# A change to a kernel

A Trainium2 kernel in raw Bass. Each change is traced through the code before it is run; then its result is given, and at the end why.

## The inputs

From the reference program:

~~~python
D_MODEL = 1024
BATCH = 1
SEQ = 512
DEPTH = 2
GRID_W = 64
CTX_LEN = 256
N_MIXERS = 4
Q_BLOCK = 128
ROPE_THETA = 10000.0
NORM_EPS = 1e-6
CONV_WIDTH = 31
CONV_PAD = CONV_WIDTH // 2
GQA_HEADS = 16
GQA_KV_HEADS = 4
GQA_GROUP = GQA_HEADS // GQA_KV_HEADS
GQA_HEAD_DIM = D_MODEL // GQA_HEADS
POOL_WINDOWS = (2, 4, 8, 16)
POOL_GROUP = D_MODEL // len(POOL_WINDOWS)
MLA_HEADS = 16
MLA_NOPE = 64
MLA_ROPE = 32
MLA_V = 64
MLA_QK = MLA_NOPE + MLA_ROPE
MLA_Q_LORA = 768
MLA_KV_LORA = 256
D_FF = 4 * D_MODEL
N_CONV = (DEPTH + 3) // N_MIXERS
N_GQA = (DEPTH + 2) // N_MIXERS
N_POOL = (DEPTH + 1) // N_MIXERS
N_MLA = DEPTH // N_MIXERS
DEPTH_2 = 1
EPS = 1e-6
CHUNK = 128
GM_GROUPS = 8
GM_GROUP_DIM = 64
GM_WIDTH = GM_GROUPS * GM_GROUP_DIM
WINDOW = 128
Q_HEADS = 8
KV_HEADS = 2
Q_PER_KV = Q_HEADS // KV_HEADS
HEAD_DIM = 64
ATTN_WIDTH = Q_HEADS * HEAD_DIM
KV_WIDTH = KV_HEADS * HEAD_DIM
REL_BUCKETS = 32
REL_MAX_EXACT = REL_BUCKETS // 2
REL_MAX_DIST = 128
TOP_K = 2
def setup_inputs(seed=0):
    out = dict(first_inputs(seed))
    for name, value in second_inputs(seed + 1).items():
        if name != "x":
            out[name + "_2"] = value
    return out
def setup_inputs(seed=0):
    import zlib
    import numpy as np
    out = dict(_drawn_inputs(seed))
    spreads = {}
    factors = {'ctx': 2.958,
     'norm1_g': 3.973,
     'conv_b_dw': 4.95,
     'conv_ln_g': 2.813,
     'conv_ln_b': 4.475,
     'gqa_q_norm': 8.0,
     'gqa_k_norm': 8.0,
     'attn_norm_g_2': 3.785,
     'gm_v_norm_g_2': 6.774,
     'gm_b_spatial_2': 4.823,
     'attn_sinks_2': 45.508,
     'ffn_norm_g_2': 3.121,
     'router_group_b_2': 4.605,
     'router_expert_b_2': 21.621}
    for name, (base, spread) in spreads.items():
        noise = np.random.default_rng([zlib.crc32(name.encode()), seed]).standard_normal(out[name].shape)
        drawn = base * np.exp(spread * noise) if base else spread * noise
        out[name] = __import__('jax').numpy.asarray(drawn.astype(out[name].dtype))
    for name, factor in factors.items():
        out[name] = (out[name] * factor).astype(out[name].dtype)
    return out
~~~

## The kernel

This version passes the check below. Parts that the changes do not touch are left out, as marked.

~~~python
from contextlib import ExitStack, contextmanager
import numpy as np
import concourse.bass as bass
from concourse import mybir
F32 = mybir.dt.float32
F32R = mybir.dt.float32r
I32 = mybir.dt.int32
U32 = mybir.dt.uint32
ALU = mybir.AluOpType
ACT = mybir.ActivationFunctionType
AX = mybir.AxisListType
P = 128
D = 1024
KT = D // P
CTX, LAT = 256, 512
# ... lines 16 to 18 left out
TAPS = 31
PAD = TAPS // 2
# ... lines 21 to 38 left out
SHIFTS = 4
TAP_BLOCKS = (3, 3, 3, 3, 3, 3, 4, 6)
GATE_AT = (16, 10, 10, 10, 10, 10, 10)
SUMS_AT = (18, 15, 15, 15, 15, 15, 13, 6)
CHUNKS_OF_TILE = ((4, 5), (6, 7), (8, 9), (10, 11), (12, 13), (14, 15), (16, 17), (18, 19, 20, 21))
LAST_CHUNKS = CHUNKS_OF_TILE[-1]
# ... lines 45 to 107 left out
    def at(self, key, more=0):
# ... lines 109 to 118 left out
        per = {k: v for k, v in per.items() if k in self.counts}
# ... lines 120 to 132 left out
def _build(nc, ctx, A, out):
    place = [16512]
    def region(nbytes):
        at = place[0]
# ... lines 137 to 147 left out
    S = Sems()
# ... lines 149 to 190 left out
    upb = [sb(f"upb{b}", [P, PAD + CTX + PAD + LAT + PAD], at=h_at + (3072, 13056)[b]) for b in range(2)]
    csum = [sb(f"csum{b}", [P, CTX + PAD + LAT], at=h_at + 6400 + 3200 * b) for b in range(2)]
    taps = [sb(f"taps{b}", [P, 32], at=h_at + 12800 + 128 * b) for b in range(2)]
    tap_rows = [sb(f"tap_rows{b}", [P, max(TAP_BLOCKS[b::2]), P], at=h_at + 16384 + 2048 * b) for b in range(2)]
    shifted = sb("shifted", [P, 4, PAD + CTX + PAD + LAT + 6], at=e_at)
# ... lines 196 to 232 left out
    rel_line = sb("rel_line", [8, 3 * P], at=u_at + 13856)
    bs_rows = sb("bs_rows", [8, P], at=u_at + 15392)
    group = sb("group", [8, 4 * P], at=u_at + 15904)
    gm_hi = sb("gm_hi", [P, 4, LAT], F32R, u_at + 8192)
    gm_lo = sb("gm_lo", [P, 4, LAT], F32R, u_at)
    gm_tmp = sb("gm_tmp", [P, LAT], at=e_at + 12288)
    mh = sb("mh", [P, KT, LAT], F32R, u_at)
    ml = sb("ml", [P, KT, LAT], F32R, e_at)
    expert_pair = [sb(f"expert_pair{r}", [P, 2 * D], at=ah_at + 8192 * r) for r in range(E_SLOTS // 2)]
    expert_in = [expert_pair[r // 2][:, r % 2 * D:r % 2 * D + D] for r in range(E_SLOTS)]
    expert_lo = [sb(f"expert_lo{r}", [P, D], F32R, ah_at + 4096 * r) for r in range(E_SLOTS)]
    expert_hi = [sb(f"expert_hi{b}", [P, D], F32R, e_at + 4096 * b) for b in range(E_HIGHS)]
    ht = sb("ht", [P, NB_L, D], at=raw_at)
    fgain = sb("fgain", [P, D], at=whi_at)
    hn = sb("hn", [P, NB_L, D], at=h_at)
    xg = sb("xg", [P, D], at=h_at + 16384)
    xgt_hi = sb("xgt_hi", [P, KT, P], F32R, h_at + 20480)
    xgt_lo = sb("xgt_lo", [P, KT, P], F32R, h_at + 43008)
    gate_s = sb("gate_s", [P, E_FF], at=h_at + 24576)
    hidt = sb("hidt", [P, E_FF], at=h_at + 26624)
    hidT_hi = sb("hidT_hi", [P, 4, P], F32R, h_at + 28672)
    hidT_lo = sb("hidT_lo", [P, 4, P], F32R, h_at + 47104)
    hidT = sb("hidT", [P, 4, P], at=h_at + 28672)
    yo = sb("yo", [P, D], at=h_at + 30720)
    yg = sb("yg", [P, KT, LAT], at=h_at + 16384)
    rw = sb("rw", [P, KT, 140], at=h_at + 43008)
    rb = sb("rb", [P, 20], at=h_at + 35456)
    ramp = sb("ramp", [P, 256], at=h_at + 32768)
    lg = sb("lg", [P, 4, 20], at=h_at + 35840)
    rt = sb("rt", [P, 24, 64], at=h_at + 36160)
    pos_i = sb("pos_i", [P, 8], U32, h_at + 42304)
    idx_all = sb("idx_all", [P, LIST], I32, h_at + 42336)
    idx1 = sb("idx1", [P, 1], U32, h_at + 42464)
    meta = sb("meta", [P, 32], I32, h_at + 42496)
    wk = sb("wk", [P, 2, NB_L], at=h_at + 42752)
    fin_s = sb("fin_s", [P, 8], at=h_at + 42784)
    both = sb("both", [P, 144], at=u_at + 16384)
    more_of = [sb(f"more_of{n}", [P, 24], at=u_at + 16960 + 96 * n) for n in range(3)]
    slot_pos = sb("slot_pos", [P, 8], at=u_at + 17248)
    slot_row = sb("slot_row", [P, 8], at=u_at + 17280)
    slot_block = sb("slot_block", [P, 8], at=u_at + 17312)
    reached = sb("reached", [P, 8, LIST + 1], at=u_at + 1024)
    token_ids = sb("token_ids", [P, NB_L * LIST], at=u_at + 6720)
    block_ids = sb("block_ids", [P, 8, LIST], at=u_at + 1824)
    row_hot = [sb(f"row_hot{n}", [P, P], at=u_at + 2624 + 512 * n) for n in range(8)]
    ga = [sb(f"ga{n}", [P, D], at=ah_at + 4096 * (4 + n)) for n in range(8)]
    osum = [ga[2 * n] for n in range(NB_L)]
    last_diag = [sb(f"last_diag{n}", [P, P], at=u_at + 8192 + 512 * n) for n in range(8)]
    last_rows = sb("last_rows", [P, NB_L, P], at=u_at + 12288)
    third_lo = [sb(f"third_lo{n}", [P, D], F32R, at) for n, at in enumerate((e_at + 12288, h_at))]
    head_hi = [[sb(f"head_hi{m}_{n}", [P, D], F32R, h_at + at + 4096 * n) for n in range(2)]
               for m, at in enumerate((16384, 4096))]
    head_lo = [[sb(f"head_lo{m}_{n}", [P, D], F32R, h_at + at + 4096 * n) for n in range(2)]
               for m, at in enumerate((36864, 24576))]
    def pb(name):
# ... lines 288 to 293 stand in the diff
    AFFINE = [(0, 0, 0), (1, 1, 24), (2, 2, 48), (3, 3, 72)]
    FULL = [(0, CTX, 1), (CTX, TOK, 0)]
    LATENT = [(CTX, TOK, 0)]
    EARLY = {n: (0, CTX, 1) if n < 3 else (CTX, 2 * CTX, 0) for n in range(1, 5)}
    LATE = {n: (CTX, TOK, 0) if n < 3 else (2 * CTX, TOK, 0) for n in range(1, 5)}
    SPLIT_SLOTS = 3
    FIRST_SPLIT = {1: 5, 2: 2, 3: 5, 4: 2}
    LATE_TAKES = {1: (1, 8, 8), 2: (0, 1, 5, 8, 8, 8), 3: (0, 4, 7), 4: (-1, 0, 1, 3, 5, 7)}
    SUM_STEP = {1: 3, 2: 3, 3: 6, 4: 6}
    SPREAD_STEP = {1: 6, 2: 6, 3: 10, 4: 10}
    def token_cols(bank, c0=0):
        return bank[:, CTX + c0:CTX + TOK]
    def slots(e, n, one, units=1, steps=0):
        def slot(i):
            one(i)
            e.n["g"] += 1
            e.n["q"] += 1
        turns = n // RING
        if turns > 1 and n % RING == 0:
            with e.loop(turns, g=RING, q=RING, u=RING * units, c=RING * steps) as i:
                for j in range(RING):
                    slot(i * RING + j)
        else:
            turns = 0
        for j in range(turns * RING, n):
            slot(j)
    def split_only(e, n, one):
        def four(count):
            for _ in range(count):
                one()
                e.n["g"] += 1
                e.n["q"] += 1
        with e.loop(n // RING, g=RING, q=RING) as i:
            four(RING)
        four(n % RING)
    qk_list = []
    for n in range(2):
        qk_list += [(kf[:, n, CTX:TOK], 0, LAT), (kf[:, n, 0:CTX], LAT, CTX)]
    qk_list += [(qf[:, n, :], 0, LAT) for n in range(KT)]
    turned_units = [n for n in range(QK_UNITS) if qk_list[n][1] == 0]
    other_units = [n for n in range(QK_UNITS) if qk_list[n][1]]
    scale_order = [0, 4, 1, 3, 5, 2, 6, 7, 8, 9, 10, 11]
    def root_columns(n, block):
        at = 20 * block + 2 * turned_units.index(n) if n in turned_units else 80 + 4 * block + 2 * other_units.index(n)
        return slice(at, at + 2)
    def root_place(n):
        width = qk_list[n][2]
        bank, at = {0: (pbk, 0), 1: (pbk, 512), 4: (pa, 512), 3: (pbk, 768)}.get(
            n, (pbk, 512 * (scale_order.index(n) % 2)))
        return bank[:, at:at + width]
    def of_product(n):
        return {0: [0, 1], 1: [2, 3], 4: [4, 5], 5: [6, 7], 8: [8, 9], 9: [10, 11]}.get(n, [])
    def q_place(n, second):
        rows = slice(HD * (n % 4 // 2), HD * (n % 4 // 2) + HD)
        return rows, n // 4 * 4 + 2 * (n % 2) + second
# ... lines 349 to 361 left out
    def feed_forward(e, up, down, up_steps=0, beside=None, head=None, tail=None):
# ... lines 363 to 373 left out
        at("after the first chunk")
# ... lines 375 to 387 left out
    wide = CTX + PAD + LAT
    def tap_sources(i):
        return ((taps[i % 2][:, 0:TAP_SPLIT], cols[:, C_TAP_A:C_TAP_A + 8 * TAP_SPLIT], column(i)),
                (taps[i % 2][:, TAP_SPLIT:TAP_SPLIT + SHIFTS], cols[:, C_MORE_TAPS:C_MORE_TAPS + 8 * SHIFTS], column(i)))
    def by_vector(i):
        return TAPS - SHIFTS * TAP_BLOCKS[i]
    def stacked_taps(first, i):
        at = {11: C_VEC + 88 + 4 * i, 7: C_VEC + 120}.get(first, 384 + 8 * (first - TAP_SPLIT) + 4 * i)
# ... lines 396 to 398 left out
    def early_place(n):
        return {1: (0, 16), 2: (1, 16), LAST_CHUNKS[1]: (0, 32), LAST_CHUNKS[2]: (1, 32)}.get(n)
    ring_chunks = [n for n in range(24) if early_place(n) is None]
    def mod_load(e, n):
        c = chunk_at(n)
        if early_place(n):
            at, _ = early_place(n)
            if n == LAST_CHUNKS[1]:
                e.eng.wait_ge(S["acc_ready"], NB_C + NB_L + 2 * KT)
            e.eng.dma_start(mod_early[at][:, :, :],
                            A["w_mod"][c // 12, :, c % 12 * 512:c % 12 * 512 + 512].rearrange("(k p) n -> p k n", p=P)
                            ).then_inc(S[f"mod_early_in{at}"], 16)
            return
        turn = ring_chunks.index(n)
        for r in range(4):
            if turn:
                e.eng.wait_ge(S["mod_used"], 4 * ring_chunks[turn - 1] + r + 1)
            e.eng.dma_start(mod_raw[r][:, :, :],
                            A["w_mod"][c // 12, 256 * r:256 * r + 256, c % 12 * 512:c % 12 * 512 + 512].rearrange(
                                "(k p) n -> p k n", p=P)).then_inc(S[f"mod_in{r}"], 16)
# ... lines 419 to 438 left out
        at = CTX if n < 3 else 0
# ... lines 440 to 470 left out
    def run_group(e, group, first=None, last=None):
        keys = [g[0] for g in group]
        ins = None
        for n, (key, o, w, m) in enumerate(group):
            ins = e.eng.matmul(o, w, m, start=keys.index(key) == n,
                               stop=len(keys) - 1 - keys[::-1].index(key) == n)
            if n == 0 and first:
                ins.then_inc(S[first], 1)
        if last:
            ins.then_inc(S[last], 1)
    def product(e, act_hi, act_lo, segs, k=KT, shift=0, out0=CTX, first="split_started", weights=None):
        h, l = weights or (whi[e.n["q"] % 2], wlo[e.n["q"] % 2])
        e.eng.wait_ge(S["lo_ready"], e.at("q", 1))
        wide = D // k
        for j in range(KT // k):
            bank = acc[e.n["u"] % 2]
            group = []
            for t in range(k):
                c = t * wide + j * P
# ... lines 490 to 493 left out
            run_group(e, group, first if j == 0 else None, "acc_ready")
# ... lines 495 to 573 left out
    def column(i):
        return bass.ds(i, 1)
    def tile_of(ap, i, *rest):
        return ap[(slice(None), bass.ds(i, 1)) + rest].rearrange("p a t -> p (a t)")
    def late_rows(n, count):
        at = 512 + 8 * (n - LAST_CHUNKS[0])
        return (acc[0] if n in LAST_CHUNKS else pbk)[:, at:at + 8 * count]
# ... lines 581 to 606 left out
    def split_norm_act(e, n, k_root, affine=None, following=0):
        first, q = e.n["u"], e.n["q"]
# ... lines 609 to 613 left out
        def square_late(i):
            e.eng.wait_ge(S["acc_free"], first + late_unit(n, i) + 3)
# ... lines 616 to 628 left out
        for i in range(KT):
            e.eng.wait_ge(S["acc_free"], first + early_unit(n, i) + 3)
# ... lines 631 to 652 left out
        e.n["u"] = first + 2 * (KT - FIRST_SPLIT[n])
# ... lines 654 to 745 left out
    def split_norm_dve(e, n, stats, k_spread, operand, take_part, affine=None, gain=None):
        first = FIRST_SPLIT[n]
# ... lines 748 to 763 left out
        def takes_late(step):
            for i in range(first, KT):
                if LATE_TAKES[n][i - first] == step:
                    take_part(i, LATE[n], late_cols(n, take_unit(e)))
        for i in range(first, KT):
# ... lines 769 to 787 left out
            by_root(i, LATE[n], "x_scaled")
        for i in range(KT):
            low(i, LATE[n], "ah_ready", operand, "al_ready")
            if i + 3 < KT:
                by_root(i + 3, LATE[n], "x_scaled")
    FIRST = (None, 0)
    def count_of(i, each, more):
        loop, ahead = i
        return ahead * each + more if loop is None else loop * each + (ahead * each + more)
    def next_to(i, more):
        return (i[0], i[1] + more)
    def weights_done(i, s):
        return s + 1 if i is FIRST else count_of(i, E_SLOTS, s - 3)
    def split_number(i, s):
        return s if i is FIRST else count_of(i, E_SPLITS, s - SPLIT_DOWN)
    def high_buffer(i, s):
        return expert_hi[(s if i is FIRST else 8 + s) % E_HIGHS]
    def row_banks(n):
        bank = (pa, pbk, None, pa, pbk, None, pa, pbk)[n]
        return (acc[0][:, 512:1024], acc[1][:, 512:1024]) if bank is None else (bank[:, 0:512], bank[:, 512:1024])
    def last_bank(b):
        return (acc[0], pa, acc[1], pbk)[b]
    def expert_load(e, ex, s, last=False):
        if s < 8 and not last:
            src = A["expert_w_gate_2" if s < 4 else "expert_w_up_2"][0, ex].rearrange("e (p k) n -> p (e k n)", k=KT)
        else:
            src = A["expert_w_down_2"][0, ex].rearrange("e (p k) n -> p (e k n)", k=4)
        e.eng.dma_start(expert_pair[s // 2][:, :], src[:, s % 4 * D:s % 4 * D + 2 * D]
                        ).then_inc(S[f"expert_in{s // 2}"], 16)
    def expert_high(e, i, s, n):
        e.eng.wait_ge(S[f"expert_in{s // 2}"], count_of(i, 16, 16 if s < 8 else 0))
        if i is not FIRST or n >= E_HIGHS:
            e.eng.wait_ge(S["weights_used"], weights_done(i, n - E_HIGHS))
        e.eng.activation(high_buffer(i, n)[:, :], expert_in[s][:, :], ACT.Copy).then_inc(S["expert_hi"], 1)
    def expert_low(e, i, s, n):
        e.eng.wait_ge(S["expert_hi"], split_number(i, n) + 1)
        e.eng.tensor_tensor(expert_lo[s][:, :], expert_in[s][:, :], high_buffer(i, n)[:, :].bitcast(F32), ALU.subtract
                            ).then_inc(S["expert_lo"], 1)
    U_TOTAL = 6 + 16 + 8 + 96 + 12 + 8 + 96 + 28 + 16 + 8 + 2 * (3 + 3) + 2 * 6 + 2 + 3
    ctx.enter_context(nc.allow_non_contiguous_dma(reason="short rows of constants"))
    block = ctx.enter_context(nc.Block())
    @block.sync
    def _(sp):
        e = Program(sp, counts="gq")
        sp.dma_start(xin[:, 0:NB_C, :], A["ctx"][0].rearrange("(b p) d -> p b d", p=P)).then_inc(S["ctx_in"], 16)
        sp.dma_start(xin[:, NB_C:, :], A["x"][0].rearrange("(b p) d -> p b d", p=P)).then_inc(S["x_in"], 16)
        pw1, pw2 = A["conv_w_pw1"][0], A["conv_w_pw2"][0]
        def load_pw(q):
            r = q % RING
            if q >= RING:
                sp.wait_ge(S["lo_ready"], q + 1 - RING)
            if q < 2 * KT:
                at = q // 2 * P + q % 2 * D
                src = pw1[:, at:at + P]
            else:
# ... lines 843 to 848 stand in the diff
            load_pw(q)
        mod_load(e, 2)
        mod_load(e, 3)
# ... lines 852 to 862 stand in the diff
        mod_load(e, 23)
        load_pw(22)
        load_pw(23)
        e.n["g"] = e.n["q"] = 3 * KT
        def load_ff(layer, beside=None):
            up = A["w_ff1"][layer]
            down = A["w_ff2"][layer]
            feed_forward(
                e, lambda c, j, b: load_slot(e, up[:, bass.ds(c * 512 + j * P, P)], KT),
                lambda c, j, b: load_slot(e, down[bass.ds(c * 512, 512), j * 256:j * 256 + 256], 4), beside=beside)
        load_ff(0)
        for i in (8, 9, 0, 1, 2, 3, 4, 5, 6, 7, 10, 11):
            load_slot(e, A["gqa_w_qkv"][0][:, i * P:i * P + P], KT)
            e.n["g"] += 1
            e.n["q"] += 1
        slots(e, KT, lambda i: load_slot(e, A["gqa_w_o"][0][:, bass.ds(i * P, P)], KT))
        def prepare_loads():
            operand_done(e, 5)
            sp.wait_ge(S["prepared"], 5)
            for dst, src in ((rel[0:BUCKETS, :], A["rel_bias_2"]), (one_hot[:, :], A["one_hot"]),
                             (ws_in[:, :, :], A["gm_w_spatial_2"][0].rearrange("g t s -> t g s")),
                             (bs_rows[:, :], A["gm_b_spatial_2"][0]), (group[:, :], A["group"])):
                sp.dma_start(dst, src).then_inc(S["prep_in"], 16)
        def prepare_line():
            sp.wait_ge(S["tables_ready"], 1)
            sp.dma_start(rel_t.ap(), rel_line[:, :]).then_inc(S["prep_in"], 16)
            sp.wait_ge(S["prep_in"], 80 + 16)
            sp.dma_start(bias_rev[:, :, :], bass.AP(rel_t, 0, [[1, P], [3 * P, 8], [1, 2 * P]])).then_inc(S["prep_in"], 16)
        load_ff(1, {"after the first chunk": prepare_loads, "after the last up": prepare_line})
        sp.dma_start(gvn[:, :], A["gm_v_norm_g_2"].to_broadcast([P, LAT])).then_inc(S["gains_in"], 16)
        sp.dma_start(sinks[:, :], A["attn_sinks_2"].to_broadcast([P, 8])).then_inc(S["gains_in"], 16)
        w_in = A["w_in_2"][0]
        slots(e, 4, lambda i: load_slot(e, w_in[:, i * P:i * P + P], KT))
        slots(e, 4, lambda i: load_slot(e, w_in[256 * i:256 * i + 256, 512:1024], 2))
        slots(e, 22, lambda i: load_slot(e, w_in[:, bass.ds(i * P + 1024, P)], KT))
        for w in ("w_proj_a_2", "w_proj_b_2"):
            for s in range(4):
                load_slot(e, A[w][0][:, s * 256:s * 256 + 256], 4)
                e.n["g"] += 1
                e.n["q"] += 1
        sp.wait_ge(S["heads2_taken"], 2 + 8)
        sp.wait_ge(S["prepared"], 6)
        sp.dma_start(rw[:, :, 60:64], A["router_group_w_2"][0].rearrange("(k p) n -> p k n", p=P)).then_inc(S["route_in"], 16)
        for g in range(4):
            sp.dma_start(rw[:, :, 64 + 4 * g:68 + 4 * g],
                         A["router_expert_w_2"][0, g].rearrange("(k p) n -> p k n", p=P)).then_inc(S["route_in"], 16)
        sp.dma_start(rb[:, 0:4], A["router_group_b_2"].to_broadcast([P, 4])).then_inc(S["route_in"], 16)
        sp.dma_start(rb[:, 4:20], A["router_expert_b_2"].rearrange("l g e -> l (g e)").to_broadcast([P, 16])
                     ).then_inc(S["route_in"], 16)
        sp.dma_start(ramp[:, :], A["ramp"]).then_inc(S["route_in"], 16)
        slots(e, KT, lambda i: load_slot(e, A["w_out_2"][0][:, bass.ds(i * P, P)], KT))
        sp.wait_ge(S["acc_ready"], U_TOTAL - KT)
        for s in range(0, E_SLOTS, 2):
            expert_load(e, slice(0, 1), s)
        sp.wait_ge(S["acc_ready"], U_TOTAL)
        sp.dma_start(fgain[:, :], A["final_norm_g_2"].rearrange("(a d) -> a d", a=1).to_broadcast([P, D])
                     ).then_inc(S["gains_in"], 16)
        for b in range(NB_L):
            sp.wait_ge(S["hn_ready"], b + 1)
            sp.dma_start(hn_d[b * P:b * P + P, :], hn[:, b, :]).then_inc(S["hn_out"], 16)
        for s in range(0, 8, 2):
            sp.wait_ge(S["weights_used"], s + 2)
            expert_load(e, slice(1, 2), s)
        sp.wait_ge(S["meta_ready"], 1)
        more = sp.value_load(meta[0:1, LIST:LIST + 1], min_val=N_EXP - 2, max_val=SLOTS_MAX - 2)
        def expert_of(i):
            return bass.ds(sp.value_load(meta[0:1, bass.ds(count_of(i, 1, 0), 1)], min_val=0, max_val=N_EXP - 1), 1)
        def load_parts(i, parts):
            ex = expert_of(i)
            for s in parts:
                sp.wait_ge(S["weights_used"], weights_done(next_to(i, -1 if s < 8 else 0), s + 1))
                expert_load(e, ex, s)
        with sp.Fori(0, more) as i:
# ... lines 936 to 938 left out
        for s in range(0, 4, 2):
            sp.wait_ge(S["weights_used"], weights_done((more, 1), s + 1))
            expert_load(e, ex, s, last=True)
        for b in range(NB_L):
            sp.wait_ge(S["final_ready"], b + 1)
            sp.dma_start(out[0, b * P:b * P + P, :], osum[b][:, :]).then_inc(S["stored"], 16)
        sp.wait_ge(S["stored"], 16 * NB_L)
    @block.scalar
    def _(act):
        e = Program(act, S["act_chain"])
        vectors = [("norm1_g", 2), ("norm2_g", 2), ("conv_b_dw", 1), ("conv_ln_g", 1), ("conv_ln_b", 1),
                   ("c", 1), ("c_ctx", 1), ("attn_norm_g_2", 1), ("ffn_norm_g_2", 1)]
        act.dma_start(mats[:, M_ID, :], A["mats"][M_ID]).then_inc(S["mats_in"], 16)
        dw = A["conv_w_dw"][0].rearrange("t (c p) -> (t c) p", p=P)
        act.dma_start(vec_rows[0:96, 0, :], A["b_mod"].rearrange("l (m p) -> (l m) p", p=P)).then_inc(S["consts_in"], 16)
        act.dma_start(vec_rows[96:128, 0, :], dw[120:152, :]).then_inc(S["consts_in"], 16)
        row = 0
        for name, count in vectors:
            src = A[name].rearrange("(c p) -> c p", p=P) if name == "c_ctx" else \
                A[name].rearrange("l (c p) -> (l c) p", p=P)
            act.dma_start(vec_rows[row:row + 8 * count, 1, :], src).then_inc(S["consts_in"], 16)
            row += 8 * count
        act.dma_start(vec_rows[0:120, 2, :], dw[0:120, :]).then_inc(S["consts_in"], 16)
        def rows_of_taps(row, n, first, tiles):
            count = 4 * len(tiles)
            act.dma_start(vec_rows[row:row + count, n, :].rearrange("m (s c) -> m s c", s=SHIFTS),
                          A["conv_w_dw"][0][first:first + SHIFTS, P * tiles[0]:P * tiles[-1] + P].rearrange(
                              "s (m c) -> m s c", c=32)).then_inc(S["consts_in"], 16)
        for b in range(4):
            rows_of_taps(32 * b, 3, TAP_SPLIT + SHIFTS * b, range(KT))
        rows_of_taps(88, 1, 11, range(KT))
        rows_of_taps(120, 1, 7, (KT - 1,))
        act.wait_ge(S["cols_ready"], 1)
        act.wait_ge(S["prepared"], 1)
        for v, c in enumerate((V_C, V_CC)):
            act.activation(silu_c[:, :, v], cols[:, C_VEC + 8 * c:C_VEC + 8 * c + 8], ACT.Silu
                           ).then_inc(S["silu_ready"], 1)
        def copy_row(n, bank):
            act.wait_ge(S["mod_used"], n * 4 + 4)
            act.activation(mod_row[n % 2][:, :], bank, ACT.Copy).then_inc(S["mod_copied"], 1)
        def first_rows():
            for n in range(2):
                copy_row(n, acc[0][:, 512 * n:512 * n + 512])
            split_first(e, split_high)
            split_first(e, split_high)
        def shift_rows():
            act.dma_start(mats[:, M_MEAN:, :], A["mats"][M_MEAN:].rearrange("n p q -> p n q")).then_inc(S["late_in"], 16)
            act.dma_start(rope[:, :, :], A["rope"].rearrange("n p t -> p n t")).then_inc(S["late_in"], 16)
            for n, name in enumerate(("gqa_q_norm", "gqa_k_norm")):
                for h in range(2):
                    act.dma_start(qk_gain[HD * h:HD * h + HD, n:n + 1],
                                  A[name].rearrange("l (d o) -> (l d) o", o=1)).then_inc(S["late_in"], 16)
            for n in (2, 3):
                copy_row(n, acc[1][:, 512 * (n - 2):512 * (n - 2) + 512])
            act.wait_ge(S["mod_added"], 4)
        e.n["u"] += NB_C + NB_L
        u0 = e.n["u"]
        norm_act(e, 0, 0, FULL, 1, first_rows, AFFINE[0], shift_rows)
        def take_taps(i):
            if i >= 2:
                act.wait_ge(S["cv_ready"], i - 1)
            for dst, src, at in tap_sources(i):
# ... lines 1001 to 1016 stand in the diff
            if i:
                act.wait_ge(S["glu_done"], i)
            act.activation(sig[:, :], token_cols(acc[1]), ACT.Sigmoid).then_inc(S["sig_ready"], 1)
            chunks = CHUNKS_OF_TILE[i]
# ... lines 1021 to 1035 stand in the diff
        def high(*_):
            split_high(e)
        def early():
            split_first(e, split_high)
        with e.loop(KT) as i:
            act.wait_ge(S["centred"], i + 1)
            act.activation(tile_of(sq, i, slice(0, TOK)), tile_of(cv, i, slice(0, TOK)), ACT.Square
                           ).then_inc(S["ln_sq_ready"], 1)
        early()
        root(e, 2, token_stat[:, 0:TOK // P])
        early()
        for i in range(KT):
            act.wait_ge(S["ln_ready"], i + 1)
            lb, lgain = C_VEC + 8 * V_LB + i, C_VEC + 8 * V_LG + i
            e.step(act.activation(y[:, i, :], cv[:, i, :], ACT.Silu, bias=cols[:, lb:lb + 1],
                                  scale=cols[:, lgain:lgain + 1]))
            act.activation(ah[:, i, :], y[:, i, :], ACT.Copy).then_inc(S["ah_ready"], 1)
        copy_row(22, pbk[:, 0:512])
        split_first(e, high)
        copy_row(23, pa[:, 0:512])
        for _ in range(KT - 3 - SPLIT_SLOTS):
            split_first(e, high)
        e.n["u"] += KT - SPLIT_SLOTS
        split_norm_act(e, 1, 3, AFFINE[1], following=2)
        def high_ff():
            u0 = e.n["u"]
            split_only(e, 64 - 2 * SPLIT_SLOTS - 2, high)
            e.n["u"] = u0 + SPLIT_SLOTS + 96 - 2 * SPLIT_SLOTS
        high_ff()
        split_norm_act(e, 2, 4, AFFINE[2])
        act.dma_start(head_pick[:, :], A["head_pick"]).then_inc(S["late_in"], 16)
        act.dma_start(head_spread[:, :, :], A["head_spread"]).then_inc(S["late_in"], 16)
        e.n["u"] += 2
        u0 = e.n["u"]
        def take_q(n):
            rows, t = q_place(n - 2, 1)
            act.wait_ge(S["acc_ready"], u0 + n + 1)
            act.activation(qf[rows, t, :], acc[(u0 + n) % 2][HD:P, 512:1024], ACT.Copy).then_inc(S["q_second"], 1)
        def take_v(j):
            act.wait_ge(S["acc_ready"], u0 + 10 + j + 1)
            act.activation(v_rows[j][:, :], token_cols(acc[(u0 + j) % 2]), ACT.Copy).then_inc(S["v_out"], 1)
        for slot in range(2, 14):
            if 3 <= slot < 12:
                high()
                e.n["g"] += 1
                e.n["q"] += 1
            if 4 <= slot < 12:
                take_q(slot - 2)
            for n in of_product(slot - 2):
                src, _, width = qk_list[n]
                act.wait_ge(S["acc_free"], u0 + slot - 2 + 3)
                if n >= 4:
                    act.wait_ge(S["q_second"], slot - 3)
                    act.wait_ge(S["qk_summed"], n - 3)
                act.activation(qk_square[n % 4][:, 0:width], src, ACT.Square).then_inc(S["qk_squared"], 1)
# ... lines 1091 to 1223 left out
        def out_rows(i):
            act.wait_ge(S["yo_act"], count_of(i, 1, 1))
            act.wait_ge(S["yo_dve"], count_of(i, 1, 1))
            act.dma_start(yo_d[bass.ds(count_of(i, P, 0), P), :], yo[:, :]).then_inc(S["yo_out"], 16)
# ... lines 1228 to 1281 left out
    def _(pool):
# ... lines 1283 to 1293 left out
        def place_taps(i):
            if i >= 2:
                pool.wait_ge(S["conv_summed"], i - 1)
            for j in range(TAP_BLOCKS[i]):
                ins = pool.tensor_tensor(tap_rows[i % 2][:, j, :].rearrange("p (g c) -> p g c", g=4),
                                         mod_pick[:, :].unsqueeze(1).to_broadcast([P, 4, 32]),
                                         stacked_taps(by_vector(i) + SHIFTS * j, i).unsqueeze(2).to_broadcast([P, 4, 32]),
# ... lines 1301 to 1344 left out
        slots(e, KT, low, units=0)
# ... lines 1346 to 1357 left out
        def gather(i):
# ... lines 1359 to 1363 left out
            pool.indirect_dma_start(
                out=xg[:, :], out_offset=None, in_=hn_d,
                in_offset=bass.IndirectOffsetOnAxis(ap=idx1[:, 0:1], axis=0)).then_inc(S["xg_in"], 16)
# ... lines 1367 to 1376 left out
        for n in range(NB_L):
            for k in range(2):
                pool.indirect_dma_start(
                    out=ga[2 * n + k][:, :], out_offset=None, in_=yo_d,
                    in_offset=bass.IndirectOffsetOnAxis(ap=pos_i[:, k * NB_L + n:k * NB_L + n + 1], axis=0)
                ).then_inc(S[f"rows_in{n}"], 16)
    @block.vector
    def _(dve):
# ... lines 1385 to 1388 left out
        for b in range(2):
            ins = dve.memset(upb[b][:, :], 0.0)
# ... lines 1391 to 1411 left out
        def modulation(n0, n, turned):
            dve.wait_ge(S["mod_turned"], n0 + n)
            m0 = 4 * chunk_at(n0)
            return TT(mod[:, m0:m0 + 4 * n, :], turned.rearrange("p (n v) -> p n v", v=2),
                      cols[:, m0:m0 + 4 * n].unsqueeze(2).to_broadcast([P, 4 * n, 2]), ALU.add
                      ).then_inc(S["mod_added"], n)
# ... lines 1418 to 1422 left out
        dve.wait_ge(S["mod_added"], 2)
        e.step(scales(0, 0, 1, V_N1))
        def shifts():
            modulation(2, 2, pbk[:, 512:528])
            dve.wait_ge(S["mod_added"], 4)
        norm_dve(e, 0, 1, FULL, 1, 0, AFFINE[0], beside=shifts)
        def gated(i):
            bank = take_unit(e)
            dve.wait_ge(S["sig_ready"], i + 1)
            TT(upb[i % 2][:, PAD:PAD + CTX], bank[:, CTX:2 * CTX], sig[:, 0:CTX], ALU.mult)
            TT(upb[i % 2][:, 2 * PAD + CTX:2 * PAD + TOK], bank[:, 2 * CTX:], sig[:, CTX:TOK], ALU.mult
               ).then_inc(S["glu_done"], 1)
            dve.wait_ge(S["glu_done"], i + 1)
            dve.sem_inc(S["acc_free"], 2)
            e.n["u"] += 2
        def tile_modulation(i):
            first, last = CHUNKS_OF_TILE[i][0], CHUNKS_OF_TILE[i][-1]
            at = 512 + 32 * (i % 2)
            modulation(first, last + 1 - first, pa[:, at:at + 8 * (last + 1 - first)])
        def conv_tile(i):
            here, part = upb[i % 2], taps[i % 2]
# ... lines 1444 to 1446 left out
            TS(csum[1][:, :], here[:, 1:1 + wide], part[:, 1:2], None, ALU.mult)
            e.step(TS(csum[0][:, :], here[:, 0:wide], part[:, 0:1], part[:, TAPS:TAPS + 1], ALU.mult, ALU.add))
            for t in range(2, by_vector(i)):
                if t == SUMS_AT[i]:
                    dve.wait_ge(S["dve_chain"], e.at("c"))
                    dve.wait_ge(S["conv_summed"], i + 1)
                    TT(csum[0][:, :], csum[0][:, :], pbk[:, 0:wide], ALU.add).then_inc(S["conv_taken"], 1)
# ... lines 1454 to 1456 left out
                STT(out=csum[t % 2][:, :], in0=here[:, t:t + wide], scalar=part[:, t:t + 1], in1=csum[t % 2][:, :],
# ... lines 1458 to 1464 left out
            TT(cv[:, i, CTX:TOK], csum[0][:, CTX + PAD:], csum[1][:, CTX + PAD:], ALU.add).then_inc(S["cv_ready"], 1)
# ... lines 1466 to 1472 left out
        modulation(LAST_CHUNKS[0], len(LAST_CHUNKS), late_rows(LAST_CHUNKS[0], len(LAST_CHUNKS)))
# ... lines 1474 to 1491 left out
        dve.wait_ge(S["mod_added"], 22)
# ... lines 1493 to 1868 left out
        over, upto = more_of[0][:, 8:24], more_of[2][:, 8:24]
# ... lines 1870 to 1994 left out
    def _(pe):
# ... lines 1996 to 2010 left out
        for b in range(NB_C):
            turn_tokens(b)
        pe.wait_ge(S["x_in"], 16)
        for b in range(NB_C, 4):
            turn_tokens(b)
        pe.wait_ge(S["consts_in"], 16 * 18)
        for n, rows in enumerate((128, 124, 120, 128)):
            ins = pe.transpose(pbk[:, P * n:P * n + rows], vec_rows[0:rows, n, :], ident[0:rows, 0:rows])
        ins.then_inc(S["vec_turned"], 1)
        for b in range(4, NB_C + NB_L):
            turn_tokens(b)
        def mod_piece(n, r, bank, after_product=False):
            early = early_place(n)
            if early:
                pe.wait_ge(S[f"mod_early_in{early[0]}"], early[1])
            else:
                pe.wait_ge(S[f"mod_in{r}"], 16 * ring_chunks.index(n) + 16)
            for k in range(2):
                rows = mod_early[early[0]][:, 2 * r + k, :] if early else mod_raw[r][:, k, :]
                part = 32 * ((2 * r + k) % 4)
                ins = pe.matmul(bank[part:part + 32, :], silu_c[:, 2 * r + k, 0:32], rows, start=r < 2, stop=r >= 2)
                if after_product and r == 0 and k == 0:
                    ins.then_inc(S["split_started"], 1)
            ins.then_inc(S["mod_used"], 1)
        def mod_chunk(n, bank, after_product=False):
            for r in range(4):
                mod_piece(n, r, bank, after_product)
        def turn_mod(n, at):
            pe.wait_ge(S["mod_copied"], n + 1)
            for j in range(4):
                ins = pe.matmul(at[:, 2 * j:2 * j + 2], mod_row[n % 2][:, P * j:P * j + P], mod_pick[:, 0:2],
                                start=True, stop=True)
            ins.then_inc(S["mod_turned"], 1)
        pe.wait_ge(S["silu_ready"], 2)
        pe.wait_ge(S["prepared"], 3)
        pe.wait_ge(S["acc_free"], e.at("u", 2))
        for n in range(2):
            mod_chunk(n, acc[0][:, 512 * n:512 * n + 512])
        def turn_scales():
            for n in range(2):
                turn_mod(n, pbk[:, 8 * n:8 * n + 8])
        spread_mean(e, 0, FULL, 1, turn_scales)
        for n in (2, 3):
            mod_chunk(n, acc[1][:, 512 * (n - 2):512 * (n - 2) + 512])
        for n in (2, 3):
            turn_mod(n, pbk[:, 512 + 8 * (n - 2):520 + 8 * (n - 2)])
        def project(i):
            product(e, ah, al, FULL, first="split_started" if i % 2 else None)
            e.n["g"] += 1
            e.n["q"] += 1
        def pair(segs, operand):
            first_pair(e, segs, operand)
            e.n["g"] += 2
            e.n["q"] += 2
        def turned_at(i, n):
# ... lines 2066 to 2072 stand in the diff
            count = TAP_BLOCKS[i]
            for c0, c1 in ((0, 512), (512, wide)):
                for j in range(count):
                    for g in range(4):
                        part = slice(32 * g, 32 * g + 32)
                        ins = pe.matmul(pbk[part, c0:c1], tap_rows[i % 2][:, j, part],
# ... lines 2079 to 2108 stand in the diff
        pe.wait_ge(S["cv_added"], KT - 1)
        for s0, s1, _ in FULL:
            pe.matmul(pa[:, CTX + s0:CTX + s1], mats[:, M_MEAN, :], cv_sum[:, s0:s1], start=True, stop=False)
        pe.wait_ge(S["cv_ready"], KT)
        for s0, s1, _ in FULL:
            ins = pe.matmul(pa[:, CTX + s0:CTX + s1], mats[:, M_MEAN, :], cv[:, KT - 1, s0:s1], start=False, stop=True)
        ins.then_inc(S["stat_ready"], 1)
        sum_over_channels(e, sq)
        spread_root_of_mean(e, FULL, 2)
        pe.wait_ge(S["conv_taken"], KT)
        mod_chunk(22, pbk[:, 0:512])
        def tile(segs, hi=ah, lo=al, **kw):
            return lambda i: product(e, hi, lo, segs, **kw)
        def part(values, weights, m, k, operand, tokens, started, between=None, step=0):
            (h, l), (hi, lo), (s0, s1, _), wide = weights, operand, tokens, D // k
            for t in range(k):
                if between:
                    between(step + t)
                c = t * wide + m * P
                for j, (w, a) in enumerate(((h, hi), (h, lo), (l, hi))):
                    ins = pe.matmul(values, w[:, c:c + P], a[:, t, s0:s1], start=t == 0 and j == 0,
                                    stop=t == k - 1 and j == 2)
                    if started and t == 0 and j == 0:
                        ins.then_inc(S["split_started"], 1)
            ins.then_inc(S["acc_ready"], 1)
            e.n["u"] += 1
        def sum_part(tokens, added, ready, done):
            blocks = range(tokens[0] // P, tokens[1] // P)
            pe.wait_ge(S[added[0]], added[1])
            pe.wait_ge(S[ready[0]], ready[1])
            for src in (square_sum[0], squares[(KT - 2) % 2]):
                for b in blocks:
                    ins = pe.matmul(pa[:, 0:6], src[:, b * P:b * P + P], to_token_column(b),
                                    start=src is square_sum[0] and b == blocks[0],
                                    stop=src is not square_sum[0] and b == blocks[-1])
            ins.then_inc(S[done], 1)
        def spread_part(tokens, done):
            for b in range(tokens[0] // P, tokens[1] // P):
                ins = pe.matmul(pa[:, CTX + b * P:CTX + b * P + P], token_stat[:, b:b + 1].to_broadcast([P, P]),
                                mats[:, M_ID, :], start=True, stop=True)
            ins.then_inc(S[done], 1)
        def split_tail(n, k, operand):
            q, units = e.n["q"], KT // k
            def between(step):
                if step == SUM_STEP[n]:
                    if n == 4:
                        pe.wait_ge(S["bias_done"], 2)
                    sum_part(EARLY[n], ("sq_added_early", (KT - 2) * n), ("sq_early", KT * n), "stat_early")
                if step == SPREAD_STEP[n]:
                    pe.wait_ge(S["root_out_early"], n)
                    spread_part(EARLY[n], "spread_early")
            for j in range(SPLIT_SLOTS):
                pe.wait_ge(S["lo_ready"], q + j + 1)
                for m in range(units):
                    pe.wait_ge(S["acc_free"], e.at("u", 1))
# ... lines 2164 to 2211 left out
        mod_chunk(23, pa[:, 0:512])
        for i in range(2, KT - SPLIT_SLOTS):
# ... lines 2214 to 2216 left out
            if i == 3:
                turn_mod(22, late_rows(22, 1))
                turn_mod(23, late_rows(23, 1))
# ... lines 2220 to 2229 left out
        def sum_heads(product_number):
            for n in of_product(product_number):
                src, at, width = qk_list[n]
# ... lines 2233 to 2236 left out
                for b in range(width // P):
# ... lines 2238 to 2638 left out
def kernel(**inputs):
# ... lines 2640 to 2644 left out
    aps = {name: nc.dram_tensor(f"in_{name}", a.shape, mybir.dt.from_np(a.dtype), kind="ExternalInput").ap()
           for name, a in arrays.items()}
    out = nc.dram_tensor("out", (1, LAT, D), F32, kind="ExternalOutput").ap()
# ... lines 2648 to 2650 left out
~~~

## The check

Each version is built for the chip and then run in the instruction-level simulator with its race detector on. The run must end, and the outputs must be finite and agree with the reference within bounds. A version can fail by a data race, a semaphore race, a deadlock, NaN or inf, wrong values, a read of memory that it has not written, or a refusal by the build. The simulator fills memory that was never written with NaN and refuses most reads of bytes that still belong to an earlier tile.

## Change 1, to the kernel above

~~~diff
--- before.py
+++ after.py
@@ -288,6 +288,8 @@
         return ctx.enter_context(nc.psum_tensor(name, [P, 1024], F32))
     acc = [pb("acc0"), pb("acc1")]
     pa, pbk = pb("pa"), pb("pb")
+    u_rows = PAD + CTX + PAD + LAT + PAD
+    u_t = nc.dram_tensor("gated_rows_dram", [P, u_rows], F32, kind="Internal")
     rel_t = nc.dram_tensor("rel_line_dram", [8, 3 * P], F32, kind="Internal")
     hn_d = nc.dram_tensor("normed_rows_dram", [LAT, D], F32, kind="Internal").ap()
     yo_d = nc.dram_tensor("expert_rows_dram", [LIST * P, D], F32, kind="Internal").ap()
@@ -843,6 +845,19 @@
                 src = pw2[:, (q - 2 * KT) * P:(q - 2 * KT) * P + P]
             sp.dma_start(raw[r][:, :].rearrange("p (k n) -> p k n", k=KT),
                          src.rearrange("(k p) n -> p k n", p=P)).then_inc(S[f"raw_in{r}"], 16)
+        def stack_rows(i):
+            sp.wait_ge(S["glu_done"], i + 1)
+            if i:
+                sp.wait_ge(S["shifted_in"], 64 * i)
+            sp.dma_start(u_t.ap(), upb[i % 2][:, :]).then_inc(S["gated_out"], 16)
+            sp.wait_ge(S["gated_out"], 16 * (i + 1))
+            if i:
+                sp.wait_ge(S["conv_summed"], i)
+            width = wide + SHIFTS * (TAP_BLOCKS[i] - 1)
+            for n in range(SHIFTS):
+                sp.dma_start(shifted[32 * n:32 * n + 32, :, 0:width],
+                             bass.AP(u_t, by_vector(i) + n, [[u_rows, 32], [32 * u_rows, 4], [1, width]])
+                             ).then_inc(S["shifted_in"], 16)
         mod_load(e, 0)
         mod_load(e, 1)
         for q in range(2):
@@ -852,11 +867,14 @@
         for q in range(2, 4):
             load_pw(q)
         for i in range(KT):
-            for n in CHUNKS_OF_TILE[i]:
+            mod_load(e, CHUNKS_OF_TILE[i][0])
+            load_pw(4 + 2 * i)
+            load_pw(5 + 2 * i)
+            for n in CHUNKS_OF_TILE[i][1:3]:
                 mod_load(e, n)
-                if n == CHUNKS_OF_TILE[i][0]:
-                    load_pw(4 + 2 * i)
-                    load_pw(5 + 2 * i)
+            stack_rows(i)
+            for n in CHUNKS_OF_TILE[i][3:]:
+                mod_load(e, n)
         mod_load(e, 22)
         load_pw(20)
         load_pw(21)
@@ -1001,16 +1019,6 @@
                 act.activation(dst, src.rearrange("p (t c) -> p t c", c=8)[:, :, at].rearrange("p t c -> p (t c)"), ACT.Copy)
             bias = C_VEC + 8 * V_CB + i
             act.activation(taps[i % 2][:, TAPS:TAPS + 1], cols[:, bias:bias + 1], ACT.Copy).then_inc(S["taps_ready"], 1)
-        def shift_rows_of(i):
-            act.wait_ge(S["glu_done"], i + 1)
-            if i:
-                act.wait_ge(S["conv_summed"], i)
-            width = wide + SHIFTS * (TAP_BLOCKS[i] - 1)
-            for g in range(4):
-                for s in range(SHIFTS):
-                    at = by_vector(i) + s
-                    act.dma_start(shifted[32 * s:32 * s + 32, g, 0:width], upb[i % 2][32 * g:32 * g + 32, at:at + width]
-                                  ).then_inc(S["shifted_in"], 16)
         take_taps(0)
         for i in range(KT):
             act.wait_ge(S["acc_ready"], u0 + 2 * i + 2)
@@ -1021,15 +1029,10 @@
             if i < KT - 1:
                 split_first(e, split_high)
                 split_first(e, split_high)
-                if i == 1:
-                    copy_row(5, pa[:, 0:512])
                 copy_row(chunks[0], pa[:, 0:512])
                 take_taps(i + 1)
-                shift_rows_of(i)
-                if i:
-                    copy_row(chunks[1], pa[:, 0:512])
+                copy_row(chunks[1], pa[:, 0:512])
             else:
-                shift_rows_of(i)
                 for n in chunks:
                     copy_row(n, acc[1][:, 512 * (n % 2):512 * (n % 2) + 512])
         e.n["u"] += 2 * KT
@@ -2066,7 +2069,7 @@
             at = 512 + 32 * (i % 2) + 8 * (n - CHUNKS_OF_TILE[i][0])
             return pa[:, at:at + 8]
         def conv_taps(i):
-            pe.wait_ge(S["shifted_in"], 256 * (i + 1))
+            pe.wait_ge(S["shifted_in"], 64 * (i + 1))
             pe.wait_ge(S["diag_ready"], i + 1)
             if i:
                 pe.wait_ge(S["conv_taken"], i)
@@ -2079,30 +2082,25 @@
                                         shifted[:, g, SHIFTS * j + c0:SHIFTS * j + c1], start=j == 0, stop=j == count - 1)
             ins.then_inc(S["conv_summed"], 1)
         pair(FULL, 0)
-        mod_chunk(4, pa[:, 0:512], after_product=True)
-        project(2)
-        pe.wait_ge(S["mod_added"], 4)
-        turn_mod(4, turned_at(0, 4))
-        project(3)
-        mod_chunk(5, pa[:, 0:512], after_product=True)
-        turn_mod(5, turned_at(0, 5))
-        for i in range(1, KT - 1):
+        for i in range(KT - 1):
             first, second = CHUNKS_OF_TILE[i]
-            mod_chunk(first, pa[:, 0:512], after_product=i > 1)
-            conv_taps(i - 1)
+            mod_chunk(first, pa[:, 0:512], after_product=True)
+            if i:
+                conv_taps(i - 1)
             pe.wait_ge(S["mod_added"], first)
             turn_mod(first, turned_at(i, first))
+            project(2 * i + 2)
             mod_chunk(second, pa[:, 0:512])
-            project(2 * i + 2)
+            project(2 * i + 3)
             turn_mod(second, turned_at(i, second))
-            project(2 * i + 3)
         conv_taps(KT - 2)
         pe.wait_ge(S["acc_free"], e.at("u", 2))
         for n in LAST_CHUNKS:
+            if n == LAST_CHUNKS[-1]:
+                conv_taps(KT - 1)
             if n >= LAST_CHUNKS[2]:
                 turn_mod(n - 2, late_rows(n - 2, 1))
             mod_chunk(n, acc[1][:, 512 * (n % 2):512 * (n % 2) + 512], after_product=n == LAST_CHUNKS[0])
-        conv_taps(KT - 1)
         for n in LAST_CHUNKS[-2:]:
             turn_mod(n, late_rows(n, 1))
         pe.wait_ge(S["late_in"], 96)
~~~

### Trace

1. The diff in order.
   - `_build` gains `u_rows` and an Internal DRAM tensor `u_t` of [128, 813] F32.
   - Sync gains `stack_rows(i)`: waits on `glu_done`, `shifted_in`, `gated_out` and `conv_summed`, one DMA `upb` to `u_t`, and four DMAs `u_t` to `shifted`.
   - Sync's loading loop places `stack_rows(i)` after the second chunk (the third for tile 7).
   - Scalar loses `shift_rows_of` (16 DMAs a tile) and its waits. `copy_row(chunks[1])` now follows `take_taps(i + 1)` for every i < 7.
   - Tensor waits for 64 * (i + 1) instead of 256 * (i + 1). Its loop now starts at i = 0, with new places for `mod_chunk`, `turn_mod` and `project`. `conv_taps(7)` moves before chunk 21.

2. Shapes. u_rows = 15+256+15+512+15 = 813, the width of `upb`, and `wide` = 783. The highest column read is by_vector + 3 + width - 1 = (31-4B) + 3 + (783+4B-4) - 1 = 812, the last column. `shifted` is 804 wide; the largest width is 783+20 = 803 for B = 6. The pattern `[[u_rows, 32], [32 * u_rows, 4], [1, width]]` makes shifted[32n+c, g, t] = u[32g+c, by_vector+n+t], exactly what the removed copies wrote. The SBUF side takes its partitions from dim 0 only, so the DMA rule on partition steps in the Trainium skill's DMA page is kept. The tensor engine reads up to 4(count-1) + 783 = width, so every column read is written.

3. Is `u_t` read only after it lands? Each DMA adds 16, and `sp.wait_ge(S["gated_out"], 16 * (i + 1))` stands between the write and the four reads. The DMA page states that queue order is no substitute for that completion semaphore; here the full count is awaited. Before tile i overwrites `u_t`, `sp.wait_ge(S["shifted_in"], 64 * i)` covers all 4i earlier reads. At i = 1 that is 64, at i = 7 it is 448. Later increments cannot fill a count early, since each tile's DMAs are issued after the previous total.

4. Is `upb` whole when copied? The copy reads columns 0 to 812, pads included, where the old copies began at by_vector. Both pads come from one `memset` of `upb[b][:, :]`, and the old copies already read the right pad behind the same `glu_done` wait. The two gated products are in order on the vector engine and the second increments `glu_done`. No newly read byte has another writer.

5. Is `upb[i % 2]` overwritten by `gated(i + 2)` during the copy? `GATE_AT` suggests that the gate runs inside the next tile's taps. It follows `conv_tile(i)`, which waits for `conv_summed` i+1; that follows the tensor wait `shifted_in` 64(i+1), which follows `gated_out`. The chain closes it. Overwriting `shifted` is closed by `sp.wait_ge(S["conv_summed"], i)`.

6. Could sync block? Tile 0: chunk 4 waits on chunk 3's use, loads 4 and 5 wait for `lo_ready` 1 and 2, and chunk 5 waits on chunk 4's use. `stack_rows(0)` then needs `glu_done` 1, hence products 0 and 1 and sigmoid 0. Chunk 6 is loaded after that, and nothing before needs it.
   Tile 1: chunk 7 waits on chunk 6's use, and the tensor engine runs chunk 6 before `conv_taps(0)`. `stack_rows(1)` needs `conv_summed` 1 (`conv_taps(0)`) and `glu_done` 2 (projects 2 and 3, already run). Chunk 8 follows, needed only at tensor i = 2. No ring forms.

7. Tensor against scalar, i = 0: `mod_chunk(4)`, then `turn_mod(4)` waiting for `mod_copied` 5. Scalar reaches `copy_row(4)` after two splits, whose last `split_started` comes from `mod_chunk(4)` itself. Then project 2, chunk 5, project 3, and `turn_mod(5)` needing `copy_row(5)`, which is now in scalar's trip 0 and awaits only chunk 5's use.
   Middle, i = 3: scalar copies chunk 10, then `take_taps(4)` waits for `cv_ready` 3, thus `conv_taps(2)`, run right after `mod_chunk(10)` in tensor trip 3. Then `copy_row(11)` follows project 8, whose weights were split in scalar trip 3. It closes.

8. Does the `split_started` total change? Old marked chunks: 4, 5, 8, 10, 12, 14, 16, 18, eight. New: 4, 6, 8, 10, 12, 14, 16, 18, eight. Product 3's completion is now signalled by chunk 6, and `conv_taps(0)` stands after it. Scalar's split of weight 5 waits for chunk 6, whose load needs only `stack_rows(0)`.

9. `turn_mod(second)` moves behind project 2i+3. That project needs the bank released by `gated(i)`, not by i+1. `tile_modulation(i)` needs `mod_turned` 2i+6, met before `conv_taps(i)`. `wait_ge(S["mod_added"], first)` keeps its place before the projects for i of 1 and up. The vector engine's exact call site is left out.

10. Banks. `pa[:, 0:512]` takes chunk `second` only after `turn_mod(first)` waited for its copy, and the next `first` after `turn_mod(second)`. Turned columns sit in `pa`'s other bank, and the `mod_added` wait precedes each new tile's write there. `mod_row[n % 2]` is rewritten by `copy_row(n + 2)` only after that chunk's matmuls, queued behind `turn_mod(n)`. At i = 0 `turn_mod(4)` moves earlier, but still behind `pair` and `mod_added` 4.

11. Tail. Chunk 18 goes into acc[1], then 19, then turn 18 and chunk 20, then `conv_taps(7)`. Its rows need `glu_done` 8, `conv_summed` 7 (`conv_taps(6)`, before the tail) and chunks 19 and 20 loaded. Chunk 19's load waits for `acc_ready` 6+16 = 22, the last project. Chunk 21's load comes after `stack_rows(7)` and its use after `conv_taps(7)`. `conv_taken` 7 comes from tile 6, whose sums were made earlier. No wait on the way to `conv_taps(7)` needs chunk 21.

12. The definition of `Sems` is left out, so whether `gated_out` comes into being on demand is not visible; `Sems()` takes no list. What earlier lived at `e_at` is also left out; `glu_done` 1 orders the first write behind both first products and sigmoid 0.

13. The riskiest access is the reuse of `u_t` and `shifted` across tiles; `shifted_in` 64 * i, `gated_out` and `conv_summed` order it. The reordered waits admit a schedule at both ends and in the middle. The forecast is a pass, with the unprinted semaphore table and aliases as the remainder.

Verdict before the run: it passes the check (chance of passing: 83 in 100).

### Result

The version passed the check. It also gave the right result on a Trainium2 chip.

## Why change 1 passed

A near version failed with a data race:

~~~text
RaceCondition: Single-core race (core 0)
WRITE(gated_rows_dram) without proper synchronization with prior op READ(gated_rows_dram) that updates shifted_in to 400, but this WRITE only waited on shifted_in >= 384. Both are SDMA packets (numbered per (queue, engine) ring, over the whole run, in the order their producers registered them): prior is packets on HWDGE queue of SP (qSPDynamicHW) engines 0,1,2,3,4,5,6,7,8,9,10,11,12,13,14,15 (#117 on engine 0); current is packets on HWDGE queue of SP (qSPDynamicHW) engines 0,1,2,3,4,5,6,7,8,9,10,11,12,13,14,15 (#129 on engine 0): the two DMAs spray these bytes over their engines differently (o [cut]
[cut]
~~~

From that version to this one:

~~~diff
--- before.py
+++ after.py
@@ -848,4 +848,6 @@
         def stack_rows(i):
             sp.wait_ge(S["glu_done"], i + 1)
+            if i:
+                sp.wait_ge(S["shifted_in"], 64 * i)
             sp.dma_start(u_t.ap(), upb[i % 2][:, :]).then_inc(S["gated_out"], 16)
             sp.wait_ge(S["gated_out"], 16 * (i + 1))
~~~

The place most easily broken is the single DRAM tensor `u_t`, which every tile rewrites after the previous tile's four reads of it. In `stack_rows(i)` the line `sp.wait_ge(S["shifted_in"], 64 * i)` stands before `sp.dma_start(u_t.ap(), upb[i % 2][:, :])`; four DMAs of 16 per tile make 64, so at that wait all 4i earlier reads have landed.

The near version differs only by lacking this `if i:` wait. Its message reports a WRITE of `gated_rows_dram` against a prior READ that brings `shifted_in` to 400, while only 384 was waited on. 384 is 64 * 6 and 400 is 384 + 16, so the read is the first of the four of tile 6 and the write is likely tile 7's; the message does not name the tile.

Without the line, the write has before it the waits on `glu_done` and, from the previous trip, `conv_summed`, which reach back only to earlier tiles' reads. Both DMAs sit on SP's queue, and that did not order them. The rule, from the Trainium skill's DMA page and the message together: one queue does not order two DMAs that spray the shared bytes over their engines differently; the completion semaphore does. The message reports a case of it: both are on SP's queue, and the wait on `shifted_in` was too low.

The read-after-write side is held by `sp.wait_ge(S["gated_out"], 16 * (i + 1))`.

The trace in hindsight. The forecast was right. Step 3 decided it: it named the rewrite of `u_t`, the wait on `shifted_in` and the counts 64 and 448, and the near version's run confirms that this wait is needed.

Step 6's "Tile 1: chunk 7 waits on chunk 6's use" is right: `early_place(n)` sets apart only chunks 1, 2, 19 and 20, so the ring wait holds for 7. Step 11's "Chunk 19's load waits for `acc_ready` 6+16 = 22" agrees with `NB_C + NB_L + 2 * KT`. Step 8's "whose load needs only `stack_rows(0)`" is too narrow: `mod_load(e, 6)` also waits on `mod_used` for chunk 5's use, which tensor trip 0 serves, so its conclusion stands. 

Steps 5, 9 and 12 leaned on left-out lines (the gate's call site, `tile_modulation`'s place, `Sems`, the memory at `e_at`); the pass settles those doubts for the checker.

To carry over. When a change routes data through one DRAM scratch tensor reused each trip, check that the rewriting DMA waits for the full completion count of all the previous trip's reads, even when reads and write are issued from the same queue, where the two spray these bytes over their engines differently.
